# A change to a kernel

A Trainium2 kernel in raw Bass. Each change is traced through the code before it is run; then its result is given, and at the end why.

## The inputs

From the reference program:

~~~python
D_MODEL = 1024
BATCH = 1
SEQ = 1024
DEPTH = 1
ATTN_HEADS = 4
HEAD_DIM = 64
V_DIM = 2 * HEAD_DIM
ATTN_WIDTH = ATTN_HEADS * V_DIM
QK_WIDTH = ATTN_HEADS * 2 * HEAD_DIM
POOL_WINDOWS = (2, 4, 8, 16)
POOL_GROUPS = len(POOL_WINDOWS)
POOL_GROUP_DIM = 128
POOL_WIDTH = POOL_GROUPS * POOL_GROUP_DIM
N_BRANCHES = 2
GATE_WIDTH = N_BRANCHES * D_MODEL
IN_COLS = 2 * QK_WIDTH + ATTN_WIDTH + POOL_WIDTH + GATE_WIDTH
D_FF = 4 * D_MODEL
BLOCK_Q = 128
EPS = 1e-6
NEG_BIG = -1e30
kernel_name = "hybrid_diffattn_pool_gated_block"
_drawn_inputs = setup_inputs
def setup_inputs(seed: int = 0) -> dict:
    key = jax.random.key(seed)
    ks = jax.random.split(key, 20)
    f = jnp.float32
    nrm = lambda k, shape, s: jax.random.normal(k, shape, f) * s
    return {
        "x": jax.random.normal(ks[0], (BATCH, SEQ, D_MODEL), f),
        "norm1_g": 1.0 + nrm(ks[1], (DEPTH, D_MODEL), 0.1),
        "w_in": nrm(ks[2], (DEPTH, D_MODEL, IN_COLS), D_MODEL ** -0.5),
        "b_gate": nrm(ks[3], (DEPTH, GATE_WIDTH), 0.1),
        "q_norm_g": 1.0 + nrm(ks[4], (DEPTH, HEAD_DIM), 0.1),
        "k_norm_g": 1.0 + nrm(ks[5], (DEPTH, HEAD_DIM), 0.1),
        "lam_params": nrm(ks[6], (DEPTH, 4, HEAD_DIM), 0.1),
        "subln_g": 1.0 + nrm(ks[7], (DEPTH, V_DIM), 0.1),
        "pool_w": nrm(ks[8], (DEPTH, POOL_GROUPS, POOL_GROUP_DIM, POOL_GROUP_DIM), POOL_GROUP_DIM ** -0.5),
        "pool_scale": 1.0 + nrm(ks[9], (DEPTH, POOL_WIDTH), 0.1),
        "w_up_attn": nrm(ks[10], (DEPTH, ATTN_WIDTH, D_MODEL), ATTN_WIDTH ** -0.5),
        "w_up_pool": nrm(ks[11], (DEPTH, POOL_WIDTH, D_MODEL), POOL_WIDTH ** -0.5),
        "w_o": nrm(ks[12], (DEPTH, D_MODEL, D_MODEL), D_MODEL ** -0.5),
        "norm2_g": 1.0 + nrm(ks[13], (DEPTH, D_MODEL), 0.1),
        "w_mlp_in": nrm(ks[14], (DEPTH, D_MODEL, D_FF), D_MODEL ** -0.5),
        "w_mlp_out": nrm(ks[15], (DEPTH, D_FF, D_MODEL), D_FF ** -0.5),
    }
def setup_inputs(seed=0):
    import zlib
    import numpy as np
    out = dict(_drawn_inputs(seed))
    spreads = {}
    factors = {}
    for name, (base, spread) in spreads.items():
        noise = np.random.default_rng([zlib.crc32(name.encode()), seed]).standard_normal(out[name].shape)
        drawn = base * np.exp(spread * noise) if base else spread * noise
        out[name] = __import__('jax').numpy.asarray(drawn.astype(out[name].dtype))
    for name, factor in factors.items():
        out[name] = (out[name] * factor).astype(out[name].dtype)
    return out
~~~

## The kernel

This version passes the check below. Parts that the changes do not touch are left out, as marked.

~~~python
from contextlib import ExitStack
import concourse.bass as bass
from concourse import mybir
F32 = mybir.dt.float32
F32R = mybir.dt.float32r
ALU = mybir.AluOpType
ACT = mybir.ActivationFunctionType
AX = mybir.AxisListType
P = 128
KB = 1024
def trunk_layer(nc, x, norm1_g, w_in, b_gate, q_norm_g, k_norm_g, lam_params, subln_g,
                pool_w, pool_scale, w_up_attn, w_up_pool, w_o, norm2_g, w_mlp_in, w_mlp_out, y):
    _, SEQ, D = x.shape
    HEAD = q_norm_g.shape[1]
    VDIM = subln_g.shape[1]
    HEADS = w_up_attn.shape[1] // VDIM
    GROUPS = pool_w.shape[1]
# ... lines 18 to 22 left out
    T = SEQ // P
    KD = D // P
# ... lines 25 to 27 left out
    QK_COLS = HEADS * 2 * HEAD
    K0, V0 = QK_COLS, 2 * QK_COLS
    X0 = V0 + HEADS * VDIM
    G0 = X0 + GROUPS * P
    HALVES = (slice(0, HT), slice(HT, SEQ))
    ALL = slice(None)
    x_rows = x.rearrange("b (t p) d -> (b t) p d", p=P)
    y_rows = y.rearrange("b (t p) d -> (b t) p d", p=P)
    w_in_v = w_in.rearrange("l (k p) c -> (l p) k c", p=P)
# ... lines 37 to 42 left out
    with ExitStack() as ctx:
        BASE = 1152
        arena_used = []
        def at(name, kb, shape, dt=F32):
            off = BASE + int(kb * KB)
            size = 4
            for n in shape[1:]:
                size *= n
            arena_used.append(off + size)
            return nc.alloc_sbuf_tensor_at(name, shape, dt, offset=off)
        def both(name, kb, shape, apart):
            return (at(name + "_hi", kb, shape, F32R), at(name + "_lo", kb + apart, shape, F32R))
        featT = both("featT", 0, [P, KD, SEQ], 32)
        attnT = both("attnT", 64, [P, HEADS, SEQ], 16)
        h_row = [at(f"h_row{i}", 68 + 4 * i, [P, D]) for i in range(2)]
        g1_row = at("g1_row", 76, [P, D])
# ... lines 59 to 71 stand in the diff
        o_sum = [at(f"o_sum{i}", 212.5 + 0.5 * i, [P, P]) for i in range(2)]
        o_square = at("o_square", 213.5, [P, P])
        attn_norm = [at(f"attn_norm{i}", 214 + 0.5 * i, [P, P]) for i in range(2)]
        mixT = both("mixT", 96, [P, GROUPS, SEQ], 16)
# ... lines 76 to 81 left out
        LOW, HIGH = slice(0, HT), slice(HT, SEQ)
        GP = 2 * D // (2 * P)
        QG4 = KD // 2
        TOP, BOTTOM = slice(0, QG4), slice(QG4, KD)
# ... lines 86 to 134 left out
        o_raw = [[at(f"o_raw{i}_{j}", kb, [P, 4, HT]) for j, kb in enumerate(places)] for i, places in enumerate(O_PLACES)]
        o_lo = [[at(f"o_lo{i}_{j}", kb, [P, 4, HT], F32R) for j, kb in enumerate(places)] for i, places in enumerate(O_PLACES)]
        o11_lo = at("o11_lo", 184, [P, 4, HT], F32R)
        o22_lo = at("o22_lo", 208, [P, 4, HT], F32R)
        p7_acc = at("p7_acc", 208, [P, QN, HT])
# ... lines 140 to 145 stand in the diff
        BLOCK = 1024
        raw = [at(f"raw{i}", 192 + 4 * i, [P, BLOCK]) for i in range(4)]
        slot_hi = at("slot_hi", 160, [P, 4, BLOCK], F32R)
        slot_lo = at("slot_lo", 176, [P, 4, BLOCK], F32R)
        more_hi = at("more_hi", 64, [P, 4, BLOCK], F32R)
        more_lo = at("more_lo", 80, [P, 4, BLOCK], F32R)
        slots = [(slot_hi[:, i], slot_lo[:, i]) for i in range(4)]
        slots += [(more_hi[:, i], more_lo[:, i]) for i in range(4)]
        ident = at("ident", 216, [P, P])
        mask = at("mask", 217, [P, P])
        N_ROWS = 2 * D // P + GROUPS + 3
        vec_rows = at("vec_rows", 218, [N_ROWS, P])
# ... lines 158 to 164 left out
        neg_half, lam_sum, lam_exp, neg_lam, k_scale, sub_scale = sm(0, 4), sm(4, 2), sm(6, 2), sm(8), sm(9), sm(10)
# ... lines 166 to 178 left out
        bank = ctx.enter_context(nc.psum_tensor("bank", [P, 8, 512], F32))
        PROJ, TA, TB, OUT = 4, 5, 6, 7
        sems = {}
        def sem(name):
            sems[name] = ctx.enter_context(nc.semaphore(name))
            return sems[name]
        passed = sem("passed")
        raw_in = [sem(f"raw_in{i}") for i in range(4)]
        x_in = [sem(f"x_in{i}") for i in range(4)]
        res_in = [sem(f"res_in{i}") for i in range(3)]
        res_out = [sem(f"res_out{i}") for i in range(3)]
        pair_in = [sem(f"pair_in{i}") for i in range(2)]
        u_out = [sem(f"u_out{i}") for i in range(7)]
        acc_in = [sem(f"acc_in{i}") for i in range(2)]
# ... lines 193 to 202 stand in the diff
         ta_full, ta_hi, ta_free, tb_full, tb_hi, tb_free, score_full, max_ready, exp_ready, recip_ready,
         coef_ready, w_tok_ready, out_full, out_part, out_free, a_squared, a_mean, a_inv, a_scaled,
         a_normed) = (sem(n) for n in (
             "proj_full", "proj_free", "qk_squared", "qk_summed", "qk_mean", "qk_inv", "qk_normed", "v_hi",
             "v_ready", "ta_full", "ta_hi", "ta_free", "tb_full", "tb_hi", "tb_free", "score_full",
             "max_ready", "exp_ready", "recip_ready", "coef_ready", "w_tok_ready", "out_full", "out_part",
             "out_free", "a_squared", "a_mean", "a_inv", "a_scaled", "a_normed"))
        masked = sem("masked")
# ... lines 211 to 230 left out
        def wait(eng, s, value):
            if not isinstance(value, int) or value > 0:
                eng.wait_ge(s, value)
        def apart(eng):
            eng.sem_inc(passed, 1)
        def steps(h):
            return 4 if isinstance(h, int) and h == HEADS else T
        def lagged(h, s, lag):
            there = s < steps(h) and not (isinstance(h, int) and (s < lag if h == 0 else h == HEADS and s >= lag))
            return there, (s - lag) % T, T * h + s - lag, (h if s >= lag else h - 1)
# ... lines 241 to 253 stand in the diff
            return wide_window[g][g % 2] if g in POOL_GROUPS else window[g]
        def first_bank(p, i):
            return PROJ if p == 0 else 2 * ((p - 1) % 2) + i
# ... lines 257 to 283 left out
        def tile_left(r):
# ... lines 285 to 292 left out
                return (a_merged, 2 * (6 + d) + i + 1) if i < 2 else (mix_split, 4 + 2 * d + i - 1)
# ... lines 294 to 300 stand in the diff
            else:
                eng.wait_ge(late_in[p - 6], 16)
        def gate_raw_loaded(eng, p):
            eng.wait_ge(raw_in[0], 16 * (RAW_LOADS[0] + p + 1))
        def up_loaded(eng, u):
            eng.wait_ge(raw_in[u % 2], 16 * (RAW_LOADS[u % 2] + (GP, 1)[u % 2] + u // 2 + 1))
# ... lines 307 to 314 left out
        def k4(ap, n):
            return ap.rearrange("p (k c) -> p k c", k=n)
# ... lines 317 to 353 left out
            return (o11_lo, o22_lo if c == 0 else b[3], o_t3_lo, o_t2_lo, o_t4_lo, b[1], b[2])[i]
# ... lines 355 to 378 stand in the diff
            sp.dma_start(vec_rows[SG:SG + 1, :], subln_g).then_inc(vec_in, 16)
            for r, g in ((QG, q_norm_g), (KG, k_norm_g)):
                for c in range(2):
# ... lines 382 to 398 stand in the diff
                else:
                    sp.wait_ge(first_done, 4 if p == 6 else 8)
                sp.dma_start(late_raw[p - 4][:], gate_cols(2 * p, P)).then_inc(raw_in[2 * p - 7] if p < 6 else late_in[p - 6], 16)
# ... lines 402 to 615 left out
        @block.gpsimd
# ... lines 617 to 629 stand in the diff
                pool.tensor_scalar(ms, ss, 1.0 / n_mean, EPS, ALU.mult, ALU.add).then_inc(mean_sem, 1)
                pool.wait_ge(mean_sem, mean_n)
                pool.tensor_tensor(out, ms, neg_half[:, 0:n], ALU.pow).then_inc(inv_sem, 1)
            def x_inverse(t, squared, mean, inv):
                inverse_root(x_ss[:, t:t + 1], D, x_ms[:, t:t + 1], x_rstd[:, t:t + 1], 1, squared, t + 1, mean, t + 1, inv)
            def output_scale(t, u):
                wait(pool, a_normed, u - 1)
# ... lines 637 to 654 stand in the diff
                    now, into = (xpT[:, g, :] if i == 0 else wide_window[g][(i - 1) % 2]), wide_window[g][i % 2]
                    if i == 0:
                        pool.wait_ge(gate_done, MIXER0 - 1)
                        pool.wait_ge(proj_free, BANK_USES * HEADS)
                    else:
                        pool.wait_ge(wide_step, wide_steps[g] + 2 * i)
                    pool.tensor_copy(into[:, 0:sh], now[:, 0:sh]).then_inc(wide_step, 1)
# ... lines 662 to 684 stand in the diff
                head(h)
            head(HEADS)
# ... lines 687 to 702 left out
        def _(act):
            def split_hi(number, r, loads, slot, used=None, used_n=0, width=BLOCK):
                act.wait_ge(raw_in[r], 16 * loads)
                if used is not None:
                    wait(act, used, used_n)
                nc.scalar.activation(slot[0][:, 0:width], raw[r][:, 0:width], ACT.Copy).then_inc(w_hi, 1)
            def x_square(t):
                act.wait_ge(x_in[t % 4], 16 * (t // 4 + 1))
                wait(act, x_squared, t)
                nc.scalar.activation(square1[:], x_tile[t % 4][:], ACT.Square,
                                     accum_out=x_ss[:, t:t + 1]).then_inc(x_squared, 1)
            def x_hi(t):
                for b in range(2):
                    act.wait_ge(xT_full, 2 * t + b + 1)
                    nc.scalar.activation(featT[0][:, 4 * b:4 * b + 4, t * P:(t + 1) * P],
                                         k4(bank[:, x_bank(t, b), :], 4), ACT.Copy).then_inc(xT_hi, 1)
            def take_projection(h, s):
                there, t, u, _ = lagged(h, s, 0)
# ... lines 721 to 728 stand in the diff
                    act.wait_ge(proj_free, use_of(h, t))
                    wait(act, qk_summed, u)
# ... lines 731 to 740 stand in the diff
                                     accum_out=exp_sum[t % 2][:, c:c + 1]).then_inc(exp_ready, 1)
            def take_pool(use, g, i):
                act.wait_ge(proj_full, use)
                apart(act)
                nc.scalar.activation(xpT[:, bass.ds(g, 1), i * HT:(i + 1) * HT], bank[:, PROJ:PROJ + 1, :],
                                     ACT.Copy).then_inc(proj_free, 1)
            def take_attn(t, of, n):
                act.wait_ge(ta_full, n)
                apart(act)
                nc.scalar.activation(attnT[0][:, bass.ds(of, 1), t * P:(t + 1) * P], bank[:, TA:TA + 1, 0:P],
                                     ACT.Copy, scale=sub_scale).then_inc(ta_hi, 1)
            def head(h, middle=None, late=None, between=None):
                first = isinstance(h, int) and h == 0
# ... lines 754 to 764 stand in the diff
                        wait(act, a_mean, u)
                        wait(act, a_squared, u)
                        nc.scalar.activation(o_square[:], o_sum[t % 2][:], ACT.Square, scale=recip[t % 4][:, 0:1],
                                             accum_out=a_ss).then_inc(a_squared, 1)
                    soft, ts, us, _ = lagged(h, s, 2)
                    there, t, u, _ = lagged(h, s, 3)
# ... lines 771 to 809 left out
                    there, t, u, _ = lagged(h, s, 3)
                    if there:
                        act.wait_ge(out_full, u + 1)
                        wait(act, out_free, u)
                        nc.scalar.activation(o_part[:], bank[:, OUT, P:2 * P], ACT.Copy).then_inc(out_part, 1)
                    there, t, u, of = lagged(h, s, 4)
                    if there and not (last and t == T - 1):
                        take_attn(t, of, ta + 1)
                        ta = ta + 1
# ... lines 819 to 845 stand in the diff
            def keep_first(p):
                act.wait_ge(first_done, 2 * p + 1)
                if p == 3:
                    act.wait_ge(a_normed, T * HEADS)
                    act.wait_ge(out_free, T * HEADS)
                    act.wait_ge(a_squared, T * HEADS)
# ... lines 852 to 918 left out
            def late(s):
                if s == 2:
# ... lines 921 to 928 stand in the diff
# ... lines 929 to 1095 left out
        def _(dve):
            def split_lo(number, r, slot, width=BLOCK):
                dve.wait_ge(w_hi, number)
                nc.vector.tensor_tensor(slot[1][:, 0:width], raw[r][:, 0:width], slot[0][:, 0:width],
                                        ALU.subtract).then_inc(w_ready, 1)
            def x_norm(t):
                dve.wait_ge(x_inv, t + 1)
                if t == 0:
                    dve.wait_ge(g1_in, 16)
                wait(dve, xT_full, 2 * (t - 1))
                nc.vector.scalar_tensor_tensor(h_row[t % 2][:], x_tile[t % 4][:], x_rstd[:, t:t + 1], g1_row[:],
                                               ALU.mult, ALU.mult).then_inc(h_ready, 1)
            def x_lo(t):
                for b in range(2):
                    dve.wait_ge(xT_hi, 2 * t + b + 1)
                    dst = (slice(None), slice(4 * b, 4 * b + 4), slice(t * P, (t + 1) * P))
# ... lines 1112 to 1118 stand in the diff
                nc.vector.tensor_tensor(lam_prod[:], pairs[:, :, 0, :], pairs[:, :, 1, :], ALU.mult).then_inc(lam_step, 1)
                dve.wait_ge(lam_step, 1)
                nc.vector.tensor_reduce(lam_sum, lam_prod[:], AX.X, ALU.add).then_inc(lam_step, 1)
                dve.wait_ge(lam_exped, 1)
                nc.vector.tensor_tensor(lam_diff, lam_exp[:, 1:2], lam_exp[:, 0:1], ALU.subtract).then_inc(lam_step, 1)
                dve.wait_ge(lam_step, 3)
                nc.vector.tensor_scalar(neg_lam, lam_diff, -LAMBDA_INIT, None, ALU.add).then_inc(lam_step, 1)
                dve.wait_ge(lam_step, 4)
                dve.wait_ge(vec_full, 1)
                nc.vector.tensor_copy(col[:], bank[:, OUT, 0:N_ROWS]).then_inc(col_ready, 1)
                dve.wait_ge(col_ready, 1)
                nc.vector.scalar_tensor_tensor(k_scale, col[:, QG:QG + 1], float(HEAD) ** -0.5, col[:, KG:KG + 1],
                                               ALU.mult, ALU.mult).then_inc(col_ready, 1)
                nc.vector.tensor_scalar(sub_scale, col[:, SG:SG + 1], 1.0 - LAMBDA_INIT, None,
                                        ALU.mult).then_inc(col_ready, 1)
                dve.wait_ge(col_ready, 3)
            def normalise_qk(h, s):
                there, t, u, _ = lagged(h, s, 1)
# ... lines 1137 to 1142 left out
            def sum_squares(h, s):
                there, t, u, _ = lagged(h, s, 0)
# ... lines 1145 to 1147 left out
            def take_attn(t, of, n):
                dve.wait_ge(ta_hi, n)
                nc.vector.scalar_tensor_tensor(attnT[1][:, bass.ds(of, 1), t * P:(t + 1) * P],
                                               bank[:, TA:TA + 1, 0:P], sub_scale,
                                               attnT[0][:, bass.ds(of, 1), t * P:(t + 1) * P],
                                               ALU.mult, ALU.subtract).then_inc(ta_free, 1)
            def head(h, middle=None, between=None):
                first = isinstance(h, int) and h == 0
# ... lines 1156 to 1166 stand in the diff
                        normalise_qk(h, s)
# ... lines 1168 to 1177 left out
                    there, t, u, _ = lagged(h, s, 3)
# ... lines 1179 to 1186 left out
                    there, t, u, _ = lagged(h, s, 3)
                    if there and t >= 4:
                        dve.wait_ge(ta_hi, ta + 1)
# ... lines 1190 to 1197 stand in the diff
                        nc.vector.tensor_scalar(attn_norm[t % 2][:], o_sum[t % 2][:], a_scale[t % 2], None,
                                                ALU.mult).then_inc(a_normed, 1)
                    there, t, u, _ = lagged(h, s, 2)
# ... lines 1201 to 1212 left out
                    there, t, u, _ = lagged(h, s, 1)
# ... lines 1214 to 1222 left out
                    there, t, u, _ = lagged(h, s, 3)
                    if there:
                        dve.wait_ge(out_part, u + 1)
                        nc.vector.tensor_tensor(o_sum[t % 2][:], bank[:, OUT, 0:P], o_part[:], ALU.add).then_inc(out_free, 1)
                    there, t, u, of = lagged(h, s, 4)
                    if there and not (last and t == T - 1):
                        take_attn(t, of, ta + 1)
# ... lines 1230 to 1253 stand in the diff
            step = [0]
# ... lines 1255 to 1259 left out
            def sums(g):
                if g == 0:
                    dve.wait_ge(gate_done, MIXER0)
                src = xpT[:, g, :]
                for i in range(g + 1):
                    sh = 1 << i
                    dst = window[g] if i == g else window[2]
# ... lines 1267 to 1269 left out
                    src = dst
            def means(g):
                w = 2 << g
                src = window_of(g)
# ... lines 1274 to 1420 left out
            def merged_lo(k, half, nth):
                dve.wait_ge(m_hi, nth)
                nc.vector.tensor_tensor(featT[1][:, k, half], mergedT[:, k, half], featT[0][:, k, half],
                                        ALU.subtract).then_inc(m_split, 1)
            def middle(s):
                if s == 2:
# ... lines 1427 to 1432 stand in the diff
                if s == 2:
                    side_add(3)
            head(HEADS, middle, between)
# ... lines 1436 to 1776 left out
        def _(pe):
            def passes(out, pairs, start=True, stop=True):
                steps = [(a, b) for (ah, al), (bh, bl) in pairs for a, b in ((ah, bh), (al, bh), (ah, bl))]
                for i, (a, b) in enumerate(steps):
                    mm = nc.tensor.matmul(out, a, b, start=start and i == 0, stop=stop and i == len(steps) - 1)
                return mm
            def cut(pair, *idx):
                return (pair[0][idx], pair[1][idx])
            def wblock(i, n=8):
                return (k4(slots[i][0], n), k4(slots[i][1], n))
            def x_transpose(t):
# ... lines 1788 to 1817 stand in the diff
                    mm = passes(bank[:, PROJ, :], [(cut(w, ALL, k), cut(featT, ALL, k, HALVES[i]))],
                                start=k == 0, stop=k == KD - 1)
                if KD - 1 in ks:
                    mm.then_inc(proj_full, 1)
            def weights_transpose(t, c):
                n = min(t + 1, 4) if c == 0 else t - 3
                b = TB if c == 0 else TA
                for k in range(n):
                    mm = nc.tensor.transpose(bank[:, b, k * P:(k + 1) * P],
                                             w_tok[:, (4 * c + k) * P:(4 * c + k + 1) * P], ident[:])
                return mm
            def first_products(p, ks):
                w = wblock(p) if p < 4 else (late_hi[p - 4], late_lo[p - 4])
                for i in range(2):
# ... lines 1832 to 1848 left out
                    mm = passes(bank[:, first_bank(p, i), :], [(cut(w, ALL, k), cut(featT, ALL, k, LOW)) for k in mine],
                                start=begins, stop=ends)
                    if ends:
                        mm.then_inc(first_done, 1)
            def scores(h, s, tb):
                there, t, u, _ = lagged(h, s, 2)
                if not there:
# ... lines 1856 to 1863 stand in the diff
                    p1 = min(n, p0 + 512)
                    for i in range(3):
                        for c in range(2):
                            rows = slice(c * HEAD, (c + 1) * HEAD)
                            a = (qT[0], qT[1], qT[0])[i][rows, t * P:(t + 1) * P]
                            b = (kT[0], kT[0], kT[1])[i][rows, p0:p1]
                            mm = nc.tensor.matmul(bank[:, 2 * c + p0 // 512, 0:p1 - p0], a, b, start=i == 0,
                                                  stop=i == 2)
                            if i == 2 and p1 == n:
                                mm.then_inc(score_full, 1)
            def head(h):
                first = isinstance(h, int) and h == 0
# ... lines 1876 to 1882 stand in the diff
                            pool_project(h - 1, 1, ks)
# ... lines 1884 to 1888 left out
                    scores_first = projects and s in (1, POOL_STEP + 1)
# ... lines 1890 to 1897 stand in the diff
                    if there:
                        pe.wait_ge(w_tok_ready, u + 1)
                        wait(pe, tb_free, tb)
# ... lines 1901 to 1904 left out
                    if there and t >= 4:
                        wait(pe, ta_free, ta)
# ... lines 1907 to 1909 left out
# ... lines 1910 to 1921 stand in the diff
                        wait(pe, tb_free, tb)
                        nc.tensor.transpose(bank[:, TB, 0:P], qk_norm[t % 2][:, 0:P], ident[:])
# ... lines 1924 to 1932 stand in the diff
# ... lines 1933 to 1936 left out
                            wide = (bank[:, OUT, 0:2 * P], hi, v_tok[:, k, :, :].rearrange("p a b -> p (a b)"))
                            narrow = (bank[:, OUT, 0:P], lo, v_tok[:, k, 0, :])
                            for i, m in enumerate((wide, narrow) if k == 0 else (narrow, wide)):
                                mm = nc.tensor.matmul(*m, start=k == 0 and i == 0, stop=k == t and i == 1)
                        mm.then_inc(out_full, 1)
                    there, t, u, _ = lagged(h, s, 4)
                    if there:
                        pe.wait_ge(a_normed, u + 1)
                        wait(pe, ta_free, ta)
                        nc.tensor.transpose(bank[:, TA, 0:P], attn_norm[t % 2][:], ident[:]).then_inc(ta_full, 1)
                        ta = ta + 1
                    if s == POOL_STEP and projects:
# ... lines 1949 to 1956 stand in the diff
            SIDES = (cut(featT, ALL, TOP, HIGH), cut(featT, ALL, BOTTOM, HIGH), side2, side3, side4)
# ... lines 1958 to 2126 left out
~~~

## The check

Each version is built for the chip and then run in the instruction-level simulator with its race detector on. The run must end, and the outputs must be finite and agree with the reference within bounds. A version can fail by a data race, a semaphore race, a deadlock, NaN or inf, wrong values, a read of memory that it has not written, or a refusal by the build. The simulator fills memory that was never written with NaN and refuses most reads of bytes that still belong to an earlier tile. The race detector takes semaphore waits and drains, with what follows from them, as order. Queue order serves between TensorE's matmuls and transposes, except in the row-tile case below; on another engine it does not order a compute instruction's write after an earlier compute instruction's read, whatever the distance. It also counts as data races, when nothing orders them, two engines on one PSUM bank and 32-partition quadrant, reads included; two matmuls from different row tiles of one tiling mode into one bank and quadrant; and two Pool instructions in which different Q7 cores both read or both write the same 16 partitions, the cores being counted from each operand's start partition. A wait on an engine's compute instruction covers its earlier compute instructions. Most reads of SBUF or PSUM bytes last written under another tensor's name are refused, padding included.

## Change 1, to the kernel above

~~~diff
--- before.py
+++ after.py
@@ -59,13 +59,15 @@
         square1 = at("square1", 84, [P, D])
         qT = both("qT", 96, [P, SEQ], 4)
         kT = both("kT", 104, [P, SEQ], 4)
+        v_w = both("v_w", 96, [P, KD, HEADS * P], 16)
+        v_part = [at(f"v_part{i}", 144 + 4 * i, [P, HEADS, 2, P], F32R) for i in range(2)]
         v_tok = at("v_tok", 112, [P, T, 2, P], F32R)
         wT = [both(f"wT{c}", 120 + 4 * c, [P, 4, P], 2) for c in range(2)]
         xpT = at("xpT", 128, [P, GROUPS, SEQ])
         x_tile = [at(f"x_tile{i}", 128 + 4 * i, [P, D]) for i in range(4)]
         prob = [at(f"prob{c}", 144 + 4 * c, [P, SEQ]) for c in range(2)]
         w_tok = at("w_tok", 152, [P, SEQ])
-        qkv = [at(f"qkv{i}", kb, [P, 3 * P]) for i, kb in enumerate((156, 157.5, 221))]
+        qkv = [at(f"qkv{i}", kb, [P, 2 * P]) for i, kb in enumerate((156, 157.5, 221))]
         qk_norm = [at(f"qk_norm{i}", 208 + i, [P, 2 * P]) for i in range(2)]
         qk_square = at("qk_square", 210, [P, 4, HEAD])
         o_part = at("o_part", 212, [P, P])
@@ -140,6 +142,7 @@
         o_t3, o_t2, o_t4 = (at(f"o_t{n}", kb, [P, 4, HT]) for n, kb in ((3, 72), (2, 80), (4, 88)))
         o_t3_lo, o_t2_lo, o_t4_lo = (at(f"o_t{n}_lo", kb, [P, 4, HT], F32R) for n, kb in ((3, 72), (2, 80), (4, 88)))
         u_store = nc.dram_tensor("u_store", [7, PAIRS, P, HT], F32, kind="Internal").ap()
+        v_store = nc.dram_tensor("v_store", [HEADS, P, T, 2, P], F32, kind="Internal").ap()
         first_store = nc.dram_tensor("first_store", [GP, P, HT], F32, kind="Internal").ap()
         gate_store = nc.dram_tensor("gate_store", [2 * GP, P, SEQ], F32, kind="Internal").ap()
         res_store = nc.dram_tensor("res_store", [T, P, D], F32, kind="Internal").ap()
@@ -193,10 +196,10 @@
         s_in = [sem(f"s_in{i}") for i in range(3)]
         o_in = [[sem(f"o_in{i}_{j}") for j in range(4)] for i in range(2)]
         vec_in, lam_sem, g1_in, g2_in, y_out = sem("vec_in"), sem("lam_sem"), sem("g1_in"), sem("g2_in"), sem("y_out")
-        zeroed, const_ready, ident_ready, mask_ready = (sem(n) for n in (
-            "zeroed", "const_ready", "ident_ready", "mask_ready"))
+        zeroed, const_ready = sem("zeroed"), sem("const_ready")
         vec_full, col_ready, lam_step, lam_exped = (sem(n) for n in ("vec_full", "col_ready", "lam_step", "lam_exped"))
         w_hi, w_ready = sem("w_hi"), sem("w_ready")
+        v_full, v_out, v_in = sem("v_full"), sem("v_out"), sem("v_in")
         x_squared, x_mean, x_inv, h_ready, xT_full, xT_hi, xT_split = (sem(n) for n in (
             "x_squared", "x_mean", "x_inv", "h_ready", "xT_full", "xT_hi", "xT_split"))
         (proj_full, proj_free, qk_squared, qk_summed, qk_mean, qk_inv, qk_normed, v_hi, v_ready,
@@ -241,13 +244,15 @@
         def at_head(h, per_head, missing):
             return 0 if isinstance(h, int) and h == 0 else per_head * h - missing
         def x_bank(t, b):
-            return 2 * b + (t != 1)
+            return 2 * (t % 2) + b
+        def v_bank(t):
+            return PROJ + t % 2
+        def head_w(h, i):
+            return HEADS + 3 * h + 1 + i
         POOL_STEP = 5
         BANK_USES = T + 2
         def use_of(h, t):
             return BANK_USES * h + t + 1 + (t > POOL_STEP)
-        X_TILES = ((1, 2), (3,), (4,), (5,), (6,), (7,))
-        PIECES = (1, 1, 2)
         FIRST_W = 4 * HEADS + 1
         GROUP_ORDER = (0, 1, 3, 2)
         def window_of(g):
@@ -294,7 +299,7 @@
             return p_gated, r - 23
         POOL_ORDER = (1, 0)
         WO_PLACE = (2, 3, 2, 3, 2, 3, 0, 1)
-        RAW_LOADS = (HEADS + 1, HEADS + 1, PIECES[2] * (HEADS + 1), HEADS + 1)
+        RAW_LOADS = (HEADS + 2, HEADS + 2, 2, HEADS + 2)
         def late_loaded(eng, p):
             if p < 6:
                 eng.wait_ge(raw_in[2 * p - 7], 16 * (RAW_LOADS[2 * p - 7] + 1))
@@ -355,24 +360,40 @@
         block = ctx.enter_context(nc.Block())
         @block.sync
         def _(sp):
-            def load(r, src, number, parts=8, behind=4, pieces=1):
-                wait(sp, w_ready, number - behind)
-                if not isinstance(number, int):
+            def load_x(t):
+                wait(sp, h_ready, t - 3)
+                sp.dma_start(x_tile[t % 4][:], x_rows[t]).then_inc(x_in[t % 4], 16)
+            def load_v_w(i):
+                src = w_in_v[:, 2 * i:2 * i + 2, V0:V0 + HEADS * P]
+                sp.dma_start(k4(raw[i][:], 2), src).then_inc(raw_in[i], 16)
+            def load(r, src, left):
+                sp.wait_ge(w_ready, left)
+                if not isinstance(left, int):
                     apart(sp)
-                dst, n = k4(raw[r][:], parts), parts // pieces
-                for i in range(pieces):
-                    sp.dma_start(dst[:, n * i:n * i + n], src[:, n * i:n * i + n]).then_inc(raw_in[r], 16)
+                sp.dma_start(k4(raw[r][:], KD), src).then_inc(raw_in[r], 16)
             def load_head(h):
-                for i, c0 in enumerate((0, K0, V0)):
-                    load(i, w_in_v[:, :, bass.ds(c0 + h * P, P)], 4 * h + 1 + i, pieces=PIECES[i])
-                load(3, w_in_v[:, :, bass.ds(X0 + (GROUPS - 1 - h) * P, P)], 4 * h + 4)
-            sp.dma_start(x_tile[0][:], x_rows[0]).then_inc(x_in[0], 16)
-            for i, c0 in enumerate((0, K0, V0)):
-                load(i, w_in_v[:, :, c0:c0 + P], 1 + i, pieces=PIECES[i])
-                if i == 0:
-                    sp.dma_start(g1_row[:], norm1_g.to_broadcast([P, D])).then_inc(g1_in, 16)
-            sp.dma_start(x_tile[1][:], x_rows[1]).then_inc(x_in[1], 16)
-            sp.dma_start(x_tile[2][:], x_rows[2]).then_inc(x_in[2], 16)
+                first = isinstance(h, int)
+                for i, c0 in enumerate((0, K0)):
+                    load(i, w_in_v[:, :, bass.ds(c0 + h * P, P)], 1 + i if first else head_w(h, i) - 3)
+                load(3, w_in_v[:, :, bass.ds(X0 + (GROUPS - 1 - h) * P, P)], 4 if first else head_w(h, 2) - 3)
+            def load_v(h):
+                if isinstance(h, int):
+                    sp.wait_ge(v_full, T)
+                    sp.wait_ge(v_out, 16 * T)
+                    src = v_store[h:h + 1]
+                else:
+                    sp.wait_ge(out_full, T * h)
+                    apart(sp)
+                    src = v_store[bass.ds(h, 1)]
+                sp.dma_start(v_tok[:].bitcast(F32), src.rearrange("o p t a c -> (o p) t a c")).then_inc(v_in, 16)
+            load_x(0)
+            load_v_w(0)
+            sp.dma_start(g1_row[:], norm1_g.to_broadcast([P, D])).then_inc(g1_in, 16)
+            load_v_w(1)
+            load_x(1)
+            load_v_w(2)
+            load_v_w(3)
+            load_x(2)
             rows_of = lambda v: v.rearrange("l (j p) -> (l j) p", p=P)
             sp.dma_start(vec_rows[BG:PS, :], rows_of(b_gate)).then_inc(vec_in, 16)
             sp.dma_start(vec_rows[PS:SG, :], rows_of(pool_scale)).then_inc(vec_in, 16)
@@ -382,17 +403,25 @@
                     sp.dma_start(vec_rows[r:r + 1, c * HEAD:(c + 1) * HEAD], g).then_inc(vec_in, 16)
             sp.dma_start(lam_in[:].rearrange("p a b -> p (a b)"),
                          lam_params.rearrange("l a b -> l (a b)").to_broadcast([P, 4 * HEAD])).then_inc(lam_sem, 16)
-            sp.dma_start(x_tile[3][:], x_rows[3]).then_inc(x_in[3], 16)
-            for t in range(4, T):
-                sp.wait_ge(h_ready, t - 3)
-                sp.dma_start(x_tile[t % 4][:], x_rows[t]).then_inc(x_in[t % 4], 16)
-            load(3, w_in_v[:, :, X0 + (GROUPS - 1) * P:X0 + GROUPS * P], 4)
+            def store_v(t):
+                sp.wait_ge(v_ready, t + 1)
+                sp.dma_start(v_store[:, :, t].rearrange("h p a c -> p h a c"), v_part[t % 2][:].bitcast(F32)).then_inc(v_out, 16)
+            load_x(3)
+            load_x(4)
+            load_x(5)
+            load_head(0)
+            for t in range(T):
+                if t + 6 < T:
+                    load_x(t + 6)
+                store_v(t)
+            load_v(0)
             with sp.Fori(1, HEADS) as h:
                 load_head(h)
+                load_v(h)
             def gate_cols(n, width):
                 return w_in_v[:, :, G0 + n * P:G0 + n * P + width]
             for p in range(4):
-                load(p, gate_cols(2 * p, P), FIRST_W + p, pieces=(*PIECES, 1)[p])
+                load(p, gate_cols(2 * p, P), (head_w(HEADS - 1, 0), head_w(HEADS - 1, 1), 3, head_w(HEADS - 1, 2))[p])
             def load_late(p):
                 if p < 6:
                     sp.wait_ge(w_ready, FIRST_W + (1 if p == 4 else 3))
@@ -617,13 +646,12 @@
         def _(pool):
             pool.memset(ident[:], 0.0).then_inc(zeroed, 1)
             pool.memset(mask[:], 0.0).then_inc(zeroed, 1)
-            pool.memset(neg_half, -0.5).then_inc(const_ready, 1)
-            pool.wait_ge(zeroed, 2)
+            pool.memset(neg_half, -0.5).then_inc(zeroed, 1)
+            pool.wait_ge(zeroed, 3)
             pool.affine_select(out=ident[:], in_=ident[:], compare_op=ALU.not_equal, fill=1.0, base=0,
-                               pattern=[[-1, P]], channel_multiplier=1).then_inc(ident_ready, 1)
+                               pattern=[[-1, P]], channel_multiplier=1).then_inc(const_ready, 1)
             pool.affine_select(out=mask[:], in_=mask[:], compare_op=ALU.is_ge, fill=NEG_BIG, base=0,
-                               pattern=[[-1, P]], channel_multiplier=1).then_inc(mask_ready, 1)
-            pool.wait_ge(const_ready, 1)
+                               pattern=[[-1, P]], channel_multiplier=1).then_inc(const_ready, 1)
             def inverse_root(ss, n_mean, ms, out, n, src, src_n, mean_sem, mean_n, inv_sem):
                 pool.wait_ge(src, src_n)
                 apart(pool)
@@ -637,18 +665,6 @@
                 inverse_root(a_ss, VDIM, a_ms, a_rstd, 1, a_squared, u + 1, a_mean, u + 1, a_inv)
                 pool.wait_ge(a_inv, u + 1)
                 pool.tensor_tensor(a_scale[t % 2], a_rstd, recip[t % 4][:, 0:1], ALU.mult).then_inc(a_scaled, 1)
-            def split_v(h, s):
-                there, t, u, of = lagged(h, s, 2)
-                if not there:
-                    return
-                if t == 0:
-                    wait(pool, out_full, T * of)
-                pool.wait_ge(proj_free, use_of(of, t))
-                apart(pool)
-                v = qkv[t % 3][:, 2 * P:3 * P]
-                pool.tensor_copy(v_tok[:, t, 0, :], v).then_inc(v_hi, 1)
-                pool.wait_ge(v_hi, u + 1)
-                pool.tensor_tensor(v_tok[:, t, 1, :], v, v_tok[:, t, 0, :], ALU.subtract).then_inc(v_ready, 1)
             def wide_sums(g, rounds):
                 for i in rounds:
                     sh = 1 << i
@@ -662,23 +678,15 @@
                     pool.tensor_tensor(into[:, sh:], now[:, sh:], now[:, 0:SEQ - sh], ALU.add).then_inc(wide_step, 1)
             def head(h):
                 for s in range(steps(h)):
-                    if isinstance(h, int) and h == 0 and s < len(X_TILES):
-                        for t in X_TILES[s]:
-                            if t + 2 < T:
-                                x_inverse(t + 2, x_squared, x_mean, x_inv)
                     there, t, u, _ = lagged(h, s, 4)
                     if there:
                         output_scale(t, u)
-                    if s < 2:
-                        split_v(h, s)
                     there, t, u, _ = lagged(h, s, 0)
                     if there:
                         wait(pool, qk_normed, u - 1)
                         inverse_root(qk_ss[t % 2], HEAD, qk_ms, qk_rstd[t % 2], 4,
                                      qk_summed, u + 1, qk_mean, u + 1, qk_inv)
-                    if s >= 2:
-                        split_v(h, s)
-            for t in range(3):
+            for t in range(T):
                 x_inverse(t, x_squared, x_mean, x_inv)
             head(0)
             with pool.Fori(1, HEADS) as h:
@@ -721,8 +729,7 @@
                 if there:
                     act.wait_ge(proj_full, use_of(h, t))
                     wait(act, qk_normed, u - 1 if t < 2 else u - 2)
-                    wait(act, v_ready, u - 1 if t < 2 else u - 2)
-                    nc.scalar.activation(qkv[t % 3][:], bank[:, PROJ, 0:3 * P], ACT.Copy).then_inc(proj_free, 1)
+                    nc.scalar.activation(qkv[t % 3][:], bank[:, PROJ, 0:2 * P], ACT.Copy).then_inc(proj_free, 1)
             def square_qk(h, s):
                 there, t, u, _ = lagged(h, s, 0)
                 if there:
@@ -731,10 +738,12 @@
                     nc.scalar.activation(qk_square[:].rearrange("p a b -> p (a b)"), qkv[t % 3][:, 0:2 * P],
                                          ACT.Square).then_inc(qk_squared, 1)
             def head_weights(h, i):
-                split_hi(4 * h + 5 + i, i, PIECES[i] * (h + 2), slots[i], proj_full, use_of(h, T - 1))
+                split_hi(head_w(h + 1, i), i, h + 3, slots[i], proj_full, use_of(h, T - 1))
             def exponential(c, t, u):
                 n = (t + 1) * P
                 act.wait_ge(max_ready, 2 * u + c + 1)
+                if isinstance(u, int) and u == 0:
+                    act.wait_ge(v_out, 16 * T)
                 wait(act, w_tok_ready, u)
                 nc.scalar.activation(prob[c][:, 0:n], bank[:, 2 * c:2 * c + 2, :].rearrange("p a b -> p (a b)")[:, 0:n],
                                      ACT.Exp, bias=neg_max[t % 2][:, c:c + 1],
@@ -754,11 +763,6 @@
                 last = steps(h) < T
                 ta, tb = at_head(h, 12, 7), at_head(h, 2 * T, 4)
                 for s in range(steps(h)):
-                    if first and s < len(X_TILES):
-                        for t in X_TILES[s]:
-                            if t + 2 < T:
-                                x_square(t + 2)
-                            x_hi(t)
                     there, t, u, _ = lagged(h, s, 4)
                     if there:
                         act.wait_ge(out_free, u + 1)
@@ -819,27 +823,44 @@
                     if s == 0 and not first:
                         take_projection(h, s)
                         square_qk(h, s)
-                    if first and s == 0:
-                        act.wait_ge(lam_step, 2)
-                        nc.scalar.activation(lam_exp, lam_sum, ACT.Exp).then_inc(lam_exped, 1)
                     if s == POOL_STEP and s < steps(h):
                         if first:
                             act.wait_ge(h_ready, T)
                         take_pool(BANK_USES * h + POOL_STEP + 2, GROUPS - 1 - h, 0)
                     if s == 2 and steps(h) == T:
-                        split_hi(4 * h + 4, 3, h + 1, slots[3], proj_full, BANK_USES * h)
+                        split_hi(head_w(h, 2), 3, h + 2, slots[3], proj_full, BANK_USES * h)
                     if s == T - 1:
-                        for i in range(3):
+                        for i in range(2):
                             head_weights(h, i)
                     if between:
                         between(s)
+            def v_w_hi(i):
+                act.wait_ge(raw_in[i], 16)
+                nc.scalar.activation(v_w[0][:, 2 * i:2 * i + 2, :], k4(raw[i][:], 2), ACT.Copy).then_inc(w_hi, 1)
+            def v_hi_part(t):
+                act.wait_ge(v_full, t + 1)
+                wait(act, v_out, 16 * (t - 1))
+                nc.scalar.activation(v_part[t % 2][:, :, 0, :], k4(bank[:, v_bank(t), :], HEADS), ACT.Copy).then_inc(v_hi, 1)
             x_square(0)
-            for i in range(3):
-                split_hi(1 + i, i, PIECES[i], slots[i])
-                if i == 1:
-                    x_hi(0)
+            v_w_hi(0)
+            v_w_hi(1)
+            x_hi(0)
+            v_w_hi(2)
+            v_w_hi(3)
             x_square(1)
             x_square(2)
+            for t in range(T):
+                if t + 1 < T:
+                    x_hi(t + 1)
+                if t + 3 < T:
+                    x_square(t + 3)
+                v_hi_part(t)
+                if t == 4:
+                    act.wait_ge(lam_step, 2)
+                    nc.scalar.activation(lam_exp, lam_sum, ACT.Exp).then_inc(lam_exped, 1)
+                if t == 5:
+                    split_hi(head_w(0, 0), 0, 2, slots[0])
+                    split_hi(head_w(0, 1), 1, 2, slots[1])
             head(0)
             with act.Fori(1, HEADS) as h:
                 head(h)
@@ -921,8 +942,10 @@
                     c11_sigmoid(0)
                     keep_first(1)
             def between(s):
+                if s == 0:
+                    split_hi(FIRST_W + 2, 2, 2, slots[2])
                 if s == 1:
-                    split_hi(FIRST_W + 3, 3, HEADS + 1, slots[3], proj_full, BANK_USES * HEADS)
+                    split_hi(FIRST_W + 3, 3, HEADS + 2, slots[3], proj_full, BANK_USES * HEADS)
             head(HEADS, middle, late, between)
             late_weights(4)
             keep_first(2)
@@ -1112,7 +1135,7 @@
                     nc.vector.tensor_tensor(featT[1][dst], k4(bank[:, x_bank(t, b), :], 4), featT[0][dst],
                                             ALU.subtract).then_inc(xT_split, 1)
             def head_weights(h, i):
-                split_lo(4 * h + 5 + i, i, slots[i])
+                split_lo(head_w(h + 1, i), i, slots[i])
             def vectors():
                 dve.wait_ge(lam_sem, 16)
                 pairs = lam_in[:].rearrange("p (a b) c -> p a b c", b=2)
@@ -1156,11 +1179,6 @@
                 last = steps(h) < T
                 ta, tb_parts = at_head(h, 12, 7), at_head(h, 3 * T, 5)
                 for s in range(steps(h)):
-                    if first and s < len(X_TILES):
-                        for t in X_TILES[s]:
-                            if t + 1 < T:
-                                x_norm(t + 1)
-                            x_lo(t)
                     there, t, u, _ = lagged(h, s, 2)
                     late_scores = there and t >= 3
                     if late_scores:
@@ -1190,8 +1208,6 @@
                         nc.vector.tensor_tensor(wT[1][1][:, 0:t - 3, :], k4(bank[:, TA, 0:(t - 3) * P], t - 3),
                                                 wT[1][0][:, 0:t - 3, :], ALU.subtract).then_inc(ta_free, 1)
                         ta = ta + 1
-                    if s == 0 and not first:
-                        head_weights(h - 1, 2)
                     there, t, u, _ = lagged(h, s, 4)
                     if there:
                         dve.wait_ge(a_scaled, u + 1)
@@ -1230,24 +1246,43 @@
                         ta = ta + 1
                     if s == 0 and not first:
                         sum_squares(h, s)
-                    if first and s == 0:
-                        vectors()
                     if s == 2 and steps(h) == T:
-                        split_lo(4 * h + 4, 3, slots[3])
+                        split_lo(head_w(h, 2), 3, slots[3])
                     if s == T - 1:
                         head_weights(h, 0)
                         head_weights(h, 1)
                     if between:
                         between(s)
-            dve.wait_ge(mask_ready, 1)
+            dve.wait_ge(const_ready, 2)
             for i in range(16):
                 nc.vector.memset(count_inv[:, i:i + 1], 1.0 / (i + 1))
+            def v_w_lo(i):
+                dve.wait_ge(w_hi, i + 1)
+                cut = (slice(None), slice(2 * i, 2 * i + 2))
+                nc.vector.tensor_tensor(v_w[1][cut], k4(raw[i][:], 2), v_w[0][cut], ALU.subtract).then_inc(w_ready, 1)
+            def v_lo_part(t):
+                dve.wait_ge(v_hi, t + 1)
+                part = v_part[t % 2]
+                nc.vector.tensor_tensor(part[:, :, 1, :], k4(bank[:, v_bank(t), :], HEADS), part[:, :, 0, :],
+                                        ALU.subtract).then_inc(v_ready, 1)
             x_norm(0)
-            for i in range(3):
-                split_lo(1 + i, i, slots[i])
-                if i == 1:
-                    x_lo(0)
+            v_w_lo(0)
+            v_w_lo(1)
+            x_lo(0)
             x_norm(1)
+            v_w_lo(2)
+            v_w_lo(3)
+            for t in range(T):
+                if t + 1 < T:
+                    x_lo(t + 1)
+                if t + 2 < T:
+                    x_norm(t + 2)
+                v_lo_part(t)
+                if t == 4:
+                    vectors()
+                if t == 5:
+                    split_lo(head_w(0, 0), 0, slots[0])
+                    split_lo(head_w(0, 1), 1, slots[1])
             head(0)
             with dve.Fori(1, HEADS) as h:
                 head(h)
@@ -1427,6 +1462,8 @@
                     c11_add(0)
                     side_add(2)
             def between(s):
+                if s == 0:
+                    split_lo(FIRST_W + 2, 2, slots[2])
                 if s == 1:
                     split_lo(FIRST_W + 3, 3, slots[3])
                     side_add(1)
@@ -1788,30 +1825,30 @@
                 pe.wait_ge(h_ready, t + 1)
                 for b in range(2):
                     if t > 1:
-                        pe.wait_ge(xT_split, 2 * (t - 1 if t > 2 else 0) + b + 1)
+                        pe.wait_ge(xT_split, 2 * (t - 2) + b + 1)
                     for k in range(4):
                         kk = 4 * b + k
                         mm = nc.tensor.transpose(bank[:, x_bank(t, b), k * P:(k + 1) * P],
                                                  h_row[t % 2][:, kk * P:(kk + 1) * P], ident[:])
                     mm.then_inc(xT_full, 1)
             def project(h, t, ks):
-                first = isinstance(h, int)
                 if 0 in ks:
                     if t == 0:
-                        pe.wait_ge(w_ready, 4 * h + 3)
-                    if first:
-                        pe.wait_ge(xT_split, 2 * t + 2)
-                    wait(pe, proj_free, use_of(h, t) - 1)
-                out = bank[:, PROJ, 0:3 * P].rearrange("p (m c) -> p m c", m=3)
+                        pe.wait_ge(w_ready, head_w(h, 1))
+                    if isinstance(h, int) and t == 0:
+                        pe.wait_ge(v_ready, T - 1)
+                    else:
+                        wait(pe, proj_free, use_of(h, t) - 1)
+                out = k4(bank[:, PROJ, 0:2 * P], 2)
                 for k in ks:
                     a = cut(featT, ALL, k, slice(t * P, (t + 1) * P))
-                    b = (slot_hi[:, 0:3, k * P:(k + 1) * P], slot_lo[:, 0:3, k * P:(k + 1) * P])
+                    b = (slot_hi[:, 0:2, k * P:(k + 1) * P], slot_lo[:, 0:2, k * P:(k + 1) * P])
                     mm = passes(out, [(a, b)], start=k == 0, stop=k == KD - 1)
                 if KD - 1 in ks:
                     mm.then_inc(proj_full, 1)
             def pool_project(h, i, ks):
                 if 0 in ks:
-                    pe.wait_ge(w_ready, 4 * h + 4)
+                    pe.wait_ge(w_ready, head_w(h, 2))
                     pe.wait_ge(proj_free, BANK_USES * h + (POOL_STEP + 1 if i == 0 else BANK_USES - 1))
                 w = wblock(3)
                 for k in ks:
@@ -1856,8 +1893,6 @@
                     return
                 n = (t + 1) * P
                 pe.wait_ge(tb_free, tb)
-                if isinstance(h, int) and h == 0 and t == 4:
-                    pe.wait_ge(xT_split, 2 * T)
                 for c in range(2):
                     wait(pe, exp_ready, 2 * (u - 1) + c + 1)
                 for p0 in range(0, n, 512):
@@ -1876,7 +1911,6 @@
                 last = steps(h) < T
                 ta, tb = at_head(h, 12, 7), at_head(h, 2 * T, 4)
                 for s in range(steps(h)):
-                    x_tiles = X_TILES[s] if first and s < len(X_TILES) else ()
                     projects = lagged(h, s, 0)[0]
                     def part(ks):
                         if s == 0 and not first:
@@ -1890,8 +1924,6 @@
                     if scores_first:
                         scores(h, s, tb)
                     part(range(second))
-                    for t in x_tiles if s else x_tiles[:1]:
-                        x_transpose(t)
                     if not scores_first:
                         scores(h, s, tb)
                     there, t, u, _ = lagged(h, s, 3)
@@ -1910,12 +1942,6 @@
                     part(range(third, 8))
                     if last and s == steps(h) - 1:
                         first_products(3, range(KD))
-                    if first and s == 0:
-                        for t in x_tiles[1:]:
-                            x_transpose(t)
-                        pe.wait_ge(vec_in, 16 * 7)
-                        nc.tensor.transpose(bank[:, OUT, 0:N_ROWS], vec_rows[:],
-                                            ident[0:N_ROWS, 0:N_ROWS]).then_inc(vec_full, 1)
                     there, t, u, _ = lagged(h, s, 1)
                     if there:
                         pe.wait_ge(qk_normed, u + 1)
@@ -1924,9 +1950,10 @@
                         nc.tensor.transpose(bank[:, TB, P:2 * P], qk_norm[t % 2][:, P:2 * P],
                                             ident[:]).then_inc(tb_full, 1)
                         tb = tb + 1
-                    there, t, u, _ = lagged(h, s, 3)
+                    there, t, u, of = lagged(h, s, 3)
                     if there:
-                        pe.wait_ge(v_ready, u + 1)
+                        if t == 0:
+                            pe.wait_ge(v_in, 16 * of + 16)
                         wait(pe, out_free, u)
                         for k in range(t + 1):
                             if k == 0:
@@ -1949,8 +1976,25 @@
                         pool_project(h, 0, range(8))
                     if s == 0 and not first and projects:
                         project(h, 0, range(8))
-            pe.wait_ge(ident_ready, 1)
+            pe.wait_ge(const_ready, 1)
+            def v_project(t):
+                pe.wait_ge(xT_split, 2 * t + 2)
+                wait(pe, v_ready, t - 1)
+                for k in range(KD):
+                    if t == 0 and k % 2 == 0:
+                        pe.wait_ge(w_ready, k // 2 + 1)
+                    mm = passes(bank[:, v_bank(t), :], [(cut(featT, ALL, k, slice(t * P, (t + 1) * P)), cut(v_w, ALL, k))],
+                                start=k == 0, stop=k == KD - 1)
+                mm.then_inc(v_full, 1)
             x_transpose(0)
+            for t in range(T):
+                if t + 1 < T:
+                    x_transpose(t + 1)
+                v_project(t)
+                if t == 2:
+                    pe.wait_ge(vec_in, 16 * 7)
+                    nc.tensor.transpose(bank[:, OUT, 0:N_ROWS], vec_rows[:],
+                                        ident[0:N_ROWS, 0:N_ROWS]).then_inc(vec_full, 1)
             head(0)
             with pe.Fori(1, HEADS) as h:
                 head(h)
~~~

### Trace

1. Inventory, in diff order.
- Allocations: `v_w` (96 to 128 KiB), `v_part` (144 to 152 KiB), and `qkv` narrowed to 2P.
- `v_store` in DRAM, `[HEADS, P, T, 2, P]`.
- Semaphores: `ident_ready` and `mask_ready` merged into `const_ready`; `v_full`, `v_out`, `v_in` added.
- Helpers: `x_bank` = 2*(t%2)+b, `v_bank` = 4 or 5, `head_w`; `X_TILES` and `PIECES` removed. `RAW_LOADS` becomes (6, 6, 2, 6).
- SP: `load_x`, `load_v_w`, `load_head`, `load_v`, `store_v`, and new gate load thresholds.
- Pool: the constants' semaphores and waits changed, `split_v` removed, `x_inverse` for all t up front.
- ACT: `take_projection` of 2P, a `v_out` wait in `exponential`, `v_w_hi`, `v_hi_part`, slot 2 split in `between(0)`.
- DVE: `v_w_lo`, `v_lo_part`, `vectors` at t=4.
- PE: `v_project`, two-slot `project`, and a `v_in` wait in place of `v_ready`.

2. Space of the new buffers. `v_w` hi is 8*512*4 = 16 KiB at 96 to 112, and lo is at 112 to 128. That covers qT, kT, v_tok and wT. `v_part` is 4*2*128*4 = 4 KiB each, exactly over `prob[0]` and `prob[1]`. featT ends at 64 KiB and x_tile begins at 128 KiB, so neither is touched.

3. Who overwrites `v_w`? v_tok comes from `load_v(0)`, which waits `v_full, T`, raised by the last matmul of each `v_project`. The eight projections are then finished. qT and kT are filled from the TB transposes, counted by `tb_full`, and wT from later PE transposes. PE issues all of these after `v_project(7)`, and matmuls complete in order, so those waits cover the reads of `v_w`.

4. Weight counters, with HEADS = 4. `v_w_lo` gives w_ready 1 to 4. `head_w` is 5, 6, 7 for head 0, then 8, 9, 10 for head 1, and 14, 15, 16 for head 3. FIRST_W is 17. `head_weights(3, 0)` and `(3, 1)` give 17 and 18, `between(0)` gives 19 and `between(1)` gives 20. The run is unbroken.

5. Raw reloads. Head 0 loads raw[0] at w_ready 1, raw[1] at 2 and raw[3] at 4, each after its reader. Head 1 uses 5, 6, 7. The gates use 14, 15, 3, 16. The raw_in[0] total is 1 + 4 + 1 = 6 = HEADS + 2, and raw_in[2] is 2. `split_hi(head_w(h + 1, i), i, h + 3, ...)` at h=3 asks for 6 loads, which agrees.

6. PSUM. `x_transpose(2)` takes banks 0 and 1 again and waits xT_split 1 and 2, the lo parts of tile 0. `v_project(2)` returns to bank 4 and waits v_ready 1, so `v_lo_part(0)` has read it. `project(0, 0)` waits `v_ready, T - 1` = 7, covering `v_lo_part(6)` on bank 4. Bank 5 is next written as TA after `a_normed` 1, a DVE increment after `v_lo_part(7)`. The vector transpose uses bank 7, which nothing else holds then. The first scores follow `tb_free`, after `x_lo(7)`.

7. Does start-up block? SP issues x0 to x3 and the v weights, then x4 at h_ready 1 and x5 at h_ready 2. `load_head(0)` needs w_ready 4, which DVE reaches after `x_norm(1)`. That needs `x_square(1)`, after `v_w_hi(3)` on ACT, whose load is already issued. SP trip 0 waits h_ready 3, given by `x_norm(2)` in DVE trip 0. ACT trip 3 squares tile 6, issued in SP trip 0. `vectors` runs after `v_lo_part(4)`, and ACT waits `lam_step, 2` only after `v_hi_part(4)`. No cycle appears.

8. Constants: PE waits const_ready 1 for ident. The mask's increment comes second from the same engine, and a wait on an engine's compute instruction covers its earlier compute instructions. DVE asks for 2. `zeroed` 3 demands all three memsets.

9. The v_part ring. ACT writes `v_part[t % 2]` after `wait(act, v_out, 16 * (t - 1))`. SP issues `store_v(t)` after `v_ready, t + 1`, and every store increments the single `v_out` by 16. At t=2 the wait is v_out >= 16, meant as "store 0 has finished reading v_part[0]". Can store 1 be in flight then?

10. Store 1 needs v_ready 2, from `v_lo_part(1)`, which needs v_hi 2. `v_hi_part(1)` waits `v_out, 0`, which the helper drops. SP then issues store 1 after `load_x(7)` at h_ready 4, from `x_norm(3)`, with no v_out wait in between. `v_project(2)` needs only v_ready 1, so ACT may stand at its v_out wait while stores 0 and 1 both run. Does one queue order their completions? The Trainium skill's DMA page says no: completion is not FIFO per issuing engine, and it warns that two in-flight DMAs sharing a semaphore can meet an earlier threshold with the later one's increments. It asks for one semaphore per in-flight slot.

11. A middle trip: at t=4 the wait is 48. Store 2 is the one meant, but store 3 may be issued at v_ready 4, unordered with this wait. Store 3's 16 can stand in for part of store 2's. At t=7 the wait is 96, with store 6 in flight beside store 5. Every trip from 2 on has it. `v_hi_part(t)` could then overwrite bytes that store t-2 still reads. The printed x_in, raw_in and res_out are split per slot, and vec_in is waited only at its full total.

12. The other uses of v_out and v_in. `sp.wait_ge(v_out, 16 * T)` and the wait in `exponential` ask for all 128, which only all eight stores can give, so prob and the v_store read are ordered. For v_in, load h waits `out_full, T * h`. PE reaches that only after having waited for load h-1, so one load is in flight at a time. PE's `16 * of + 16` is sound.

13. Operand legality. `v_store` and both bitcasts are F32, so there is no cast on an HWDGE queue. The v_project output is 512 fp32, one bank. Slot 2 is written in `between(0)` under its own name.

14. Weighing. Arithmetic, layout, banks and progress all hold. The fault is the threshold on `v_out` in `v_hi_part`, first at t=2, where increments of store 0 and store 1 can both meet 16. Nothing printed orders store 1's increment against that wait, so it should be reported as a semaphore race. The related overwrite of v_part is its consequence and ranks second. A pass would need a detector that treats DMAs of one queue as completing in order. The forecast is a semaphore race.

Verdict before the run: it fails with a semaphore race (chance of passing: 10 in 100).

### Result

The version failed with a semaphore race.

~~~text
SemaphoreRace: Activation (I-1478) waits for semaphore $151 v_out >= 16, which can be met by SP (I-303) (incremented it to 16) and also by SP (I-307) (incremented it to 32): on hardware the wait may pass after either.
~~~

## Trying a fix

Steps 9 to 11 found this fault. Activation's `v_out >= 16` (I-1478) is `v_hi_part(2)`; SP's I-303 and I-307 are stores 0 and 1, reaching 16 and 32. No semaphore is free for a split, so here each store is made to follow the previous completion.

~~~diff
--- before.py
+++ after.py
@@ -406,4 +406,5 @@
             def store_v(t):
                 sp.wait_ge(v_ready, t + 1)
+                wait(sp, v_out, 16 * t)
                 sp.dma_start(v_store[:, :, t].rearrange("h p a c -> p h a c"), v_part[t % 2][:].bitcast(F32)).then_inc(v_out, 16)
             load_x(3)
~~~

Store t now starts only after `v_out` has reached 16 * t, when every earlier store has landed. The increments of store t - 1 thus follow those that the wait for 16 * (t - 1) counts, so they cannot stand in. SP waits only on DMAs already issued, which adds no cycle, and no semaphore is added. The `v_part` ring and the full waits for 128 stay. What remains is a fault that the race hid. Chance of passing: 83 in 100.

The patched version passed the check.

The pass confirms that the added `wait(sp, v_out, 16 * t)` ends the race; the patched version was not run on a chip. The patch cures the fault and gives up the overlap of two stores that use different `v_part` slots. "No semaphore is free for a split" rests on left-out lines, since no printed total of semaphores shows it. No other printed place needs mending.

## Why change 1 failed

The rule is that a wait for a count identifies one DMA only if no later DMA on the same semaphore can be issued before that count is reached. An increment ordered after those that the wait counted is safe, and the repair supplies that order. The rule is on the Trainium skill's DMA page. Before the change v was split on Pool straight into `v_tok`, under `v_hi` and `v_ready`, with no store and no ring drained by DMAs. On a chip, ACT could overwrite bytes that store 0 still reads and corrupt the stored v (not run).

The trace in hindsight. The forecast was right, by the real cause. Step 10 decided it: store 1 is issued "with no v_out wait in between". Recounted, the thresholds 48 at t=4 and 96 at t=7, the total of 128 and the `head_w` chain from 5 to 16 hold, as does its continuation to 20. The later trips in step 11 share the fault, though the message names only the first. The `v_part` overwrite ranked second is its consequence, and the added wait removes it. The pass of the patched version also agrees with the trace on banks, raw reloads, progress and `v_in`. The closings on `tb_free` in step 6 and on what fills qT, kT and wT in step 3 rest partly on left-out lines.

To carry over. When DMAs share one completion semaphore and a wait asks for an intermediate count, as in a ring of buffers, check whether a later DMA can be issued before the threshold for the earlier one is met; if it can, an intermediate threshold does not identify which DMA finished.
